# A change to a kernel

A Trainium2 kernel in Tile for eight cores. Each change is traced through the code before it is run; then its result is given, and at the end why.

## The inputs

From the reference program:

~~~python
D_MODEL = 2048
BATCH = 1
SEQ = 512
DEPTH = 1
D_MIX = D_MODEL
WIDTH_A = D_MIX // 2
WIDTH_B = D_MIX - WIDTH_A
CHUNK = 128
HEADS_A = 8
DH_A = WIDTH_A // HEADS_A
HEADS_B = 16
DH_B = WIDTH_B // HEADS_B
Q_BLOCK = 128
EPS = 1e-6
SPLIT_SIZES = (WIDTH_A, WIDTH_A, WIDTH_A, WIDTH_B, WIDTH_B, WIDTH_B, WIDTH_B, HEADS_B)
D_IN = sum(SPLIT_SIZES)
kernel_name = "hybrid_gmlp_forgetting_attn_block"
_drawn_inputs = setup_float32
def setup_float32(seed: int = 0) -> dict:
    key = jax.random.key(0)
    ks = jax.random.split(key, 16)
    f32 = jnp.float32
    nrm = lambda k, shape: jax.random.normal(k, shape, dtype=f32)
    row_scale = (1.0 / jnp.sqrt(jnp.arange(1, CHUNK + 1, dtype=f32)))[None, None, :, None]
    b_f = jnp.linspace(1.0, 5.0, HEADS_B, dtype=f32)[None, :] + 0.1 * nrm(ks[11], (DEPTH, HEADS_B))
    return {
        "x": nrm(ks[0], (BATCH, SEQ, D_MODEL)),
        "c": nrm(ks[1], (BATCH, D_MODEL)),
        "norm_g": 1.0 + 0.1 * nrm(ks[2], (DEPTH, D_MODEL)),
        "w_ada": nrm(ks[3], (DEPTH, D_MODEL, 3 * D_MODEL)) * D_MODEL ** -0.5,
        "b_ada": 0.01 * nrm(ks[4], (DEPTH, 3 * D_MODEL)),
        "w_in": nrm(ks[5], (DEPTH, D_MODEL, D_IN)) * D_MODEL ** -0.5,
        "ln_v_g": 1.0 + 0.1 * nrm(ks[6], (DEPTH, WIDTH_A)),
        "ln_v_b": 0.01 * nrm(ks[7], (DEPTH, WIDTH_A)),
        "w_s": nrm(ks[8], (DEPTH, HEADS_A, CHUNK, CHUNK)) * row_scale,
        "b_s": 1.0 + 0.1 * nrm(ks[9], (DEPTH, HEADS_A, CHUNK)),
        "b_f": b_f,
        "w_out": nrm(ks[10], (DEPTH, D_MIX, D_MODEL)) * D_MIX ** -0.5,
        "final_g": 1.0 + 0.1 * nrm(ks[12], (D_MODEL,)),
    }
def setup_float32(seed=0):
    import zlib
    import numpy as np
    out = dict(_drawn_inputs(seed))
    spreads = {}
    factors = {'b_ada': 4.974, 'ln_v_b': 8.0}
    for name, (base, spread) in spreads.items():
        noise = np.random.default_rng([zlib.crc32(name.encode()), seed]).standard_normal(out[name].shape)
        drawn = base * np.exp(spread * noise) if base else spread * noise
        out[name] = __import__('jax').numpy.asarray(drawn.astype(out[name].dtype))
    for name, factor in factors.items():
        out[name] = (out[name] * factor).astype(out[name].dtype)
    return out
def setup_inputs():
    return {k: jnp.asarray(v).astype(jnp.bfloat16) for k, v in setup_float32(0).items()}
~~~

## The kernel

This version passes the check below.

~~~python
from contextlib import ExitStack
from concourse import mybir
import concourse.bass as bass
bf = mybir.dt.bfloat16
f32 = mybir.dt.float32
i32 = mybir.dt.int32
ACT = mybir.ActivationFunctionType
ALU = mybir.AluOpType
AX = mybir.AxisListType
ET = mybir.EngineType
PS = bass.MemoryType.PSUM
EPS = 1e-6
NEG = -1.0e30
def input_shard_spec():
    r = ("core_a", "core_b", "hbm")
    return {
        "c": (None, r),
        "w_ada": (None, r, None),
        "ln_v_g": (None, r),
        "ln_v_b": (None, r),
        "w_s": (None, r, None, None),
        "b_s": (None, r, None),
        "b_f": (None, r),
        "w_out": (None, None, r),
        "final_g": (r,),
    }
def kernel(tc, ins, outs):
    nc = tc.nc
    x, c, w_ada, b_ada, w_in = ins["x"], ins["c"], ins["w_ada"], ins["b_ada"], ins["w_in"]
    out = outs[0]
    V, S, T, G, D = nc.vector, nc.scalar, nc.tensor, nc.gpsimd, nc.sync
    dep = lambda a, b: tc.add_manual_dep(
        a.ins, b.ins.name, mybir.DependencyInfo(mybir.DependencyClass.Sync, mybir.DependencyReason.DATA), reason="order")
    with ExitStack() as es:
        sb = es.enter_context(tc.tile_pool(name="sb", bufs=1))
        rot = es.enter_context(tc.tile_pool(name="rot", bufs=2))
        pz = es.enter_context(tc.tile_pool(name="pz", bufs=4, space=PS))
        pq = es.enter_context(tc.tile_pool(name="pq", bufs=2, space=PS))
        pt = es.enter_context(tc.tile_pool(name="pt", bufs=1, space=PS))
        pm = es.enter_context(tc.tile_pool(name="pm", bufs=1, space=PS))
        def t(shape, dt, name):
            return sb.tile(shape, dt, name=name)
        modr = [t([128, 8, 16], f32, f"modr{s}") for s in range(2)]
        xq = [t([128, 4, 8, 64], bf, f"xq{q}") for q in range(4)]
        str_ = t([128, 8, 8], f32, "statr")
        gr = t([128, 8, 2], f32, "gater")
        yr = [t([128, 8, 2, 128], bf, f"yr{i}") for i in range(4)]
        fr = [t([128, 8, 129], f32, f"fr{i}") for i in range(4)]
        ident = t([128, 128], bf, "ident")
        G.memset(ident[:], 0.0)
        G.affine_select(out=ident[:], in_=ident[:], compare_op=ALU.not_equal, fill=1.0, base=0,
                        pattern=[[-1, 128]], channel_multiplier=1)
        eps = t([128, 1], f32, "eps")
        G.memset(eps[:], EPS)
        ones = t([128, 128], f32, "ones")
        G.memset(ones[:], 1.0)
        triu = t([128, 128], f32, "triu")
        G.affine_select(out=triu[:], in_=ones[:], compare_op=ALU.is_ge, fill=0.0, base=0,
                        pattern=[[1, 128]], channel_multiplier=-1)
        mneg = t([128, 128], bf, "mneg")
        G.memset(mneg[:], 0.0)
        G.affine_select(out=mneg[:], in_=mneg[:], compare_op=ALU.is_ge, fill=NEG, base=0,
                        pattern=[[-1, 128]], channel_multiplier=1)
        idf = t([128, 128], f32, "idf")
        G.tensor_copy(out=idf[:], in_=ident[:])
        qa = t([128, 4, 2, 68], bf, "qa")
        ka = t([128, 4, 2, 68], bf, "ka")
        G.memset(qa[:], 1.0)
        scr = t([128, 4], f32, "scr")
        es.enter_context(nc.allow_low_precision(reason="bf16 data path"))
        cc = es.enter_context(tc.collective(
            replica_groups=[list(range(8))],
            shared_outs=[b[:] for b in (*modr, *xq, str_, gr, *yr, *fr)], sems=16))
        sems = list(cc.sems)
        def bcast(o, i, **kw):
            s = sems.pop(0)
            n = cc.remote_dma_broadcast_einops(o, i, remote_sem=s, **kw)
            cc.wait_inc(s, n, acquire=[o])
        es.enter_context(tc.manual_schedule(engines={ET.PE, ET.Activation, ET.DVE, ET.SP}))
        chain = []
        def load(o, i, gate=3):
            d = D.dma_start(out=o, in_=i)
            if len(chain) >= gate:
                dep(d, chain[-gate])
            chain.append(d)
            return d
        pidS = S.partition_id()
        xown = t([64, 2048], bf, "xown")
        S.dma_start(out=xown[:], in_=x[0, bass.ds(pidS * 64, 64), :])
        S.activation(out=scr[:, 0:1], in_=eps[:], func=ACT.Gelu)
        pack = t([66, 128], bf, "pack")
        wada = [t([128, 2, 2, 1024], bf, f"wada{s}") for s in range(2)]
        wadg = t([128, 2, 2048], bf, "wadg")
        ada_src = w_ada[0, :, 0:4096].rearrange("(k p) (g h c) -> p h k g c", p=128, g=2, h=2)
        load(wada[0][:, 0, 0], ada_src[:, 0, 0, 0], 99)
        D.dma_start(out=pack[64:66, :], in_=c[0, :].rearrange("(k p) -> k p", p=128))
        D.dma_start(out=pack[0:48, :], in_=b_ada[0, :].rearrange("(k p) -> k p", p=128))
        D.dma_start(out=pack[48:64, :], in_=ins["norm_g"][0, :].rearrange("(k p) -> k p", p=128))
        load(wada[0][:, 0, 1], ada_src[:, 0, 0, 1], 99)
        load(wada[0][:, 1], ada_src[:, 0, 1], 99)
        pid = D.partition_id()
        w1 = t([128, 16, 386], bf, "w1")
        w2 = t([128, 16, 512], bf, "w2")
        wsrc = w_in[0, :, 0:7168].rearrange("(k p) (g c) -> p k g c", p=128, c=1024)[:, :, :, bass.ds(pid * 128, 128)]
        fsrc = w_in[0, :, bass.ds(pid * 2 + 7168, 2)].rearrange("(k p) c -> p k c", p=128)
        def ld1(k, n):
            for i, g in enumerate((1, 3, 4)):
                load(w1[:, k:k + n, i * 128:(i + 1) * 128], wsrc[:, k:k + n, g])
        def ld2(k, n):
            for i, g in enumerate((0, 2, 5, 6)):
                load(w2[:, k:k + n, i * 128:(i + 1) * 128], wsrc[:, k:k + n, g])
        load(w1[:, :, 384:386], fsrc)
        ld1(0, 4)
        load(wada[1][:, 0], ada_src[:, 1, 0])
        load(wada[1][:, 1], ada_src[:, 1, 1])
        ld1(4, 4)
        ld1(8, 4)
        ld1(12, 4)
        ld2(0, 4)
        ld2(4, 4)
        ld2(8, 4)
        ld2(12, 4)
        bsT = t([128, 1], bf, "bsT")
        lng = t([128, 128], bf, "lng")
        lnb = t([128, 128], bf, "lnb")
        bfb = t([128, 2], bf, "bfb")
        wsn = t([128, 128], bf, "wsn")
        fgb = t([128, 256], bf, "fgb")
        S.dma_start(out=bfb[:], in_=ins["b_f"][0, :].unsqueeze(0).to_broadcast([128, 2]))
        S.dma_start(out=wsn[:], in_=ins["w_s"][0, 0])
        S.dma_start(out=bsT[:], in_=ins["b_s"][0, 0, :].unsqueeze(1))
        bgb = t([128, 256], bf, "bgb")
        wo = t([128, 16, 256], bf, "wo")
        xs = t([128, 4, 256], bf, "xs")
        load(wadg[:], w_ada[0, :, 4096:6144].rearrange("(k p) c -> p k c", p=128))
        load(bgb[:], b_ada[0, bass.ds(pid * 256 + 4096, 256)].unsqueeze(0).to_broadcast([128, 256]))
        load(lng[:], ins["ln_v_g"][0, :].unsqueeze(0).to_broadcast([128, 128]))
        load(lnb[:], ins["ln_v_b"][0, :].unsqueeze(0).to_broadcast([128, 128]))
        load(wo[:, 0:8], ins["w_out"][0, 0:1024].rearrange("(k p) c -> p k c", p=128))
        load(wo[:, 8:16], ins["w_out"][0, 1024:2048].rearrange("(k p) c -> p k c", p=128))
        load(xs[:], x[0, :, bass.ds(pid * 256, 256)].rearrange("(n p) c -> p n c", p=128))
        load(fgb[:], ins["final_g"][:].unsqueeze(0).to_broadcast([128, 256]))
        ps = pt.tile([128, 68], bf, name="t")
        T.transpose(out=ps[:, 0:66], in_=pack[:], identity=ident[0:66, 0:66])
        packT = t([128, 66], f32, "packT")
        V.tensor_copy(out=packT[:], in_=ps[:, 0:66])
        th = t([128, 2], f32, "th")
        ch = t([128, 2], f32, "ch")
        cO = t([128, 2], bf, "cO")
        S.activation(out=th[:], in_=packT[:, 64:66], func=ACT.Tanh, scale=0.5)
        V.tensor_scalar(out=ch[:], in0=packT[:, 64:66], scalar1=0.5, scalar2=None, op0=ALU.mult)
        V.scalar_tensor_tensor(out=cO[:], in0=th[:], scalar=1.0, in1=ch[:], op0=ALU.add, op1=ALU.mult)
        def rsqrt_neg(y, v, p, n, tag):
            h = t([p, n], f32, tag + "h")
            w = t([p, n], f32, tag + "w")
            V.tensor_scalar(out=y.bitcast(i32), in0=v.bitcast(i32), scalar1=1, scalar2=None, op0=ALU.arith_shift_right)
            V.tensor_scalar(out=y.bitcast(i32), in0=y.bitcast(i32), scalar1=-1, scalar2=0x5F3759DF,
                            op0=ALU.mult, op1=ALU.add)
            V.tensor_scalar(out=h[:], in0=v, scalar1=0.5, scalar2=None, op0=ALU.mult)
            for _ in range(3):
                V.tensor_tensor(out=w[:], in0=y, in1=y, op=ALU.mult)
                V.tensor_tensor(out=w[:], in0=w[:], in1=h[:], op=ALU.mult)
                V.scalar_tensor_tensor(out=y, in0=w[:], scalar=-1.5, in1=y, op0=ALU.add, op1=ALU.mult)
        sq = t([64, 2048], bf, "sq")
        ssum = t([64, 2], f32, "ssum")
        S.activation(out=sq[:, 0:1024], in_=xown[:, 0:1024], func=ACT.Square, accum_out=ssum[:, 0:1])
        V.scalar_tensor_tensor(out=sq[:, 1024:2048], in0=xown[:, 1024:2048], scalar=1.0, in1=xown[:, 1024:2048],
                               op0=ALU.mult, op1=ALU.mult, accum_out=ssum[:, 1:2])
        ms_ = t([64, 1], f32, "ms_")
        rst = t([64, 1], f32, "rst")
        V.tensor_tensor(out=ms_[:], in0=ssum[:, 0:1], in1=ssum[:, 1:2], op=ALU.add)
        V.tensor_scalar(out=ms_[:], in0=ms_[:], scalar1=1.0 / 2048, scalar2=EPS, op0=ALU.mult, op1=ALU.add)
        rsqrt_neg(rst[:], ms_[:], 64, 1, "n0")
        xn = t([64, 2048], bf, "xn")
        xnT = t([128, 16, 64], bf, "xnT")
        for q in range(4):
            V.tensor_scalar(out=xn[:, q * 512:(q + 1) * 512], in0=xown[:, q * 512:(q + 1) * 512],
                            scalar1=rst[:], scalar2=-1.0, op0=ALU.mult, op1=ALU.mult)
            ps = pq.tile([128, 4, 64], bf, name="q")
            for k in range(4):
                T.transpose(out=ps[:, k, :], in_=xn[:, (q * 4 + k) * 128:(q * 4 + k + 1) * 128],
                            identity=ident[0:64, 0:64])
            S.copy(out=xnT[:, q * 4:(q + 1) * 4, :], in_=ps[:])
            bcast(xq[q][:], xnT[:, q * 4:(q + 1) * 4, :], repeat="R p k t -> S p k R t")
        hT = t([128, 16, 512], bf, "hT")
        aco = t([128, 16], f32, "aco")
        sco = t([128, 16], f32, "sco")
        def gemv(s):
            gp = pt.tile([128, 16], f32, name="t")
            for g in range(2):
                for j in range(8):
                    col = g * 8 + j
                    for kk in range(2):
                        T.matmul(out=gp[:, col:col + 1], lhsT=wada[s][:, kk, g, j * 128:(j + 1) * 128],
                                 rhs=cO[:, kk:kk + 1], start=(kk == 0), stop=(kk == 1))
            ms = t([128, 16], f32, f"ms{s}")
            S.copy(out=ms[:], in_=gp[:])
            bcast(modr[s][:], ms[:], repeat="R p f -> S p R f")
        def coef(s):
            red = t([128, 16], f32, f"red{s}")
            V.tensor_reduce(out=red[:], in_=modr[s][:].rearrange("p r f -> p f r"), axis=AX.X, op=ALU.add)
            sl = slice(s * 8, s * 8 + 8)
            V.tensor_tensor(out=sco[:, sl], in0=red[:, 0:8], in1=packT[:, s * 8:8 + s * 8], op=ALU.add)
            V.scalar_tensor_tensor(out=aco[:, sl], in0=red[:, 8:16], scalar=1.0, in1=packT[:, 16 + s * 8:24 + s * 8],
                                   op0=ALU.add, op1=ALU.add)
            V.tensor_tensor(out=aco[:, sl], in0=aco[:, sl], in1=packT[:, 48 + s * 8:56 + s * 8], op=ALU.mult)
        def make_h(k):
            V.tensor_scalar(out=hT[:, k, :], in0=xq[k // 4][:, k % 4].rearrange("p r t -> p (r t)"),
                            scalar1=aco[:, k:k + 1], scalar2=sco[:, k:k + 1], op0=ALU.mult, op1=ALU.add)
        gemv(0)
        coef(0)
        for k in range(8):
            make_h(k)
        z1 = [pz.tile([128, 512], f32, name="z") for _ in range(4)]
        def p1(k, n):
            T.matmul(out=z1[n][:, 0:386], lhsT=hT[:, k, n * 128:(n + 1) * 128], rhs=w1[:, k, :],
                     start=(k == 0), stop=(k == 15))
        for k in range(4):
            for n in range(4):
                p1(k, n)
        gemv(1)
        coef(1)
        for k in range(8, 16):
            make_h(k)
        for k in range(4, 12):
            for n in range(4):
                p1(k, n)
        wsT = t([128, 128], bf, "wsT")
        ps = pt.tile([128, 128], bf, name="t")
        T.transpose(out=ps[:], in_=wsn[:], identity=ident[:])
        V.tensor_copy(out=wsT[:], in_=ps[:])
        G.affine_select(out=wsT[:], in_=wsT[:], compare_op=ALU.is_ge, fill=0.0, base=0,
                        pattern=[[1, 128]], channel_multiplier=-1)
        va = t([128, 4, 128], f32, "va")
        vb = t([128, 4, 128], bf, "vb")
        st = t([128, 8], f32, "st")
        vsq = t([128, 128], bf, "vsq")
        fz = t([128, 4, 2], f32, "fz")
        for n in range(4):
            for k in range(12, 16):
                p1(k, n)
            V.tensor_tensor(out=fz[:, n], in0=z1[n][:, 384:386], in1=bfb[:], op=ALU.add)
            S.activation(out=va[:, n], in_=z1[n][:, 0:128], func=ACT.Gelu, accum_out=st[:, n:n + 1])
            V.tensor_scalar(out=qa[:, n, :, 0:64], in0=z1[n][:, 128:256].rearrange("p (h d) -> p h d", h=2),
                            scalar1=0.125, scalar2=None, op0=ALU.mult)
            S.copy(out=ka[:, n, :, 0:64], in_=z1[n][:, 256:384].rearrange("p (h d) -> p h d", h=2))
            V.scalar_tensor_tensor(out=vsq[:], in0=va[:, n], scalar=1.0, in1=va[:, n], op0=ALU.mult, op1=ALU.mult,
                                   accum_out=st[:, 4 + n:5 + n])
        bcast(str_[:], st[:], repeat="R p f -> S p R f")
        z2 = {}
        def p2(k, n):
            if n not in z2:
                z2[n] = pz.tile([128, 512], f32, name="z")
            T.matmul(out=z2[n][:], lhsT=hT[:, k, n * 128:(n + 1) * 128], rhs=w2[:, k, :],
                     start=(k == 0), stop=(k == 15))
        def pair(*ks):
            for k in ks:
                p2(k, 0)
                p2(k, 1)
        fa = t([128, 8], f32, "fa")
        S.activation(out=fa[:], in_=fz[:].rearrange("p n h -> p (n h)"), func=ACT.Softplus, scale=-1.0)
        S.activation(out=scr[:, 1:2], in_=eps[:], func=ACT.Exp)
        qT = t([67, 2, 512], bf, "qT")
        kT = t([67, 2, 512], bf, "kT")
        def tr(src, dst, h, eng):
            ps = pt.tile([128, 512], bf, name="t")
            for n in range(4):
                T.transpose(out=ps[0:67, n * 128:(n + 1) * 128], in_=src[:, n, h, 0:67], identity=ident[:])
            eng(out=dst[:, h, :], in_=ps[0:67, :])
        pair(0, 1, 2)
        tr(qa, qT, 0, V.tensor_copy)
        pair(3)
        tr(qa, qT, 1, V.tensor_copy)
        Fp = pm.tile([128, 512], f32, name="m")
        T.matmul(out=Fp[:, 0:8], lhsT=triu[:], rhs=fa[:], start=True, stop=False, skip_group_check=True)
        for m in range(3):
            T.matmul(out=Fp[:, 2 * m + 2:8], lhsT=ones[:],
                     rhs=fa[:, 2 * m:2 * m + 2].unsqueeze(1).to_broadcast([128, 3 - m, 2]),
                     start=False, stop=(m == 2), skip_group_check=True)
        nF = t([128, 4, 2], f32, "nF")
        Fv = Fp[:, 0:8].rearrange("p (n h) -> p n h", h=2)
        V.tensor_copy(out=ka[:, :, :, 64], in_=Fv)
        V.tensor_tensor(out=nF[:], in0=Fv, in1=ka[:, :, :, 64], op=ALU.subtract)
        V.tensor_copy(out=ka[:, :, :, 65], in_=nF[:])
        V.tensor_tensor(out=ka[:, :, :, 66], in0=nF[:], in1=ka[:, :, :, 65], op=ALU.subtract)
        pair(4)
        tr(ka, kT, 0, V.tensor_copy)
        pair(5)
        tr(ka, kT, 1, S.copy)
        PT = {}
        rs = {}
        Pt = {}
        def score(n, h):
            L = (n + 1) * 128
            sp = pq.tile([128, 512], f32, name="q")
            T.matmul(out=sp[:, 0:L], lhsT=qT[:, h, n * 128:L], rhs=kT[:, h, 0:L], start=True, stop=False,
                     skip_group_check=True)
            T.matmul(out=sp[:, n * 128:L], lhsT=ident[:], rhs=mneg[:], start=False, stop=True,
                     skip_group_check=True)
            nm = rot.tile([128, 1], f32, name="nm")
            V.tensor_reduce(out=nm[:], in_=sp[:, 0:L], axis=AX.X, op=ALU.max, negate=True)
            P = Pt[n, h] = rot.tile([128, 512], bf, name="P")
            r = rs[n, h] = t([128, 1], f32, f"rs{n}{h}")
            S.activation(out=P[:, 0:L], in_=sp[:, 0:L], func=ACT.Exp, bias=nm[:], accum_out=r[:])
        def ptr(n, h):
            L = (n + 1) * 128
            P, r = Pt[n, h], rs[n, h]
            ptp = pt.tile([128, 512], bf, name="t")
            for m in range(n + 1):
                T.transpose(out=ptp[:, m * 128:(m + 1) * 128], in_=P[:, m * 128:(m + 1) * 128], identity=ident[:])
            p = PT[n, h] = t([128, 512], bf, f"PT{n}{h}")
            (S.copy if h else V.tensor_copy)(out=p[:, 0:L], in_=ptp[:, 0:L])
            V.reciprocal(out=r[:], in_=r[:])
        units = [(n, h) for n in range(4) for h in range(2)]
        pair(6)
        score(*units[0])
        for i in range(1, 8):
            pair(6 + i)
            score(*units[i])
            ptr(*units[i - 1])
        pair(14)
        ptr(*units[7])
        pair(15)
        S.activation(out=scr[:, 2:3], in_=eps[:], func=ACT.Gelu)
        sr = t([128, 8], f32, "sr")
        mu = t([128, 4], f32, "mu")
        var = t([128, 4], f32, "var")
        rv = t([128, 4], f32, "rv")
        vl = t([128, 4, 128], bf, "vl")
        V.tensor_reduce(out=sr[:], in_=str_[:].rearrange("p r f -> p f r"), axis=AX.X, op=ALU.add)
        V.tensor_scalar(out=mu[:], in0=sr[:, 0:4], scalar1=1.0 / 1024, scalar2=None, op0=ALU.mult)
        V.tensor_tensor(out=var[:], in0=mu[:], in1=mu[:], op=ALU.mult)
        V.scalar_tensor_tensor(out=var[:], in0=sr[:, 4:8], scalar=1.0 / 1024, in1=var[:], op0=ALU.mult, op1=ALU.subtract)
        V.tensor_scalar(out=var[:], in0=var[:], scalar1=0.0, scalar2=EPS, op0=ALU.max, op1=ALU.add)
        rsqrt_neg(rv[:], var[:], 128, 4, "n1")
        V.tensor_scalar(out=rv[:], in0=rv[:], scalar1=-1.0, scalar2=None, op0=ALU.mult)
        for n in range(4):
            V.tensor_scalar(out=va[:, n], in0=va[:, n], scalar1=mu[:, n:n + 1], scalar2=rv[:, n:n + 1],
                            op0=ALU.subtract, op1=ALU.mult)
        G.tensor_tensor(out=va[:], in0=va[:], in1=lng[:].unsqueeze(1).to_broadcast([128, 4, 128]), op=ALU.mult)
        G.tensor_tensor(out=vl[:], in0=va[:], in1=lnb[:].unsqueeze(1).to_broadcast([128, 4, 128]), op=ALU.add)
        bs2 = t([128, 1], f32, "bs2")
        V.tensor_copy(out=bs2[:], in_=bsT[:])
        mx = t([128, 512], f32, "mx")
        ob = t([128, 4, 128], f32, "ob")
        yT = [t([128, 2, 128], bf, f"yT{n}") for n in range(4)]
        ys = [t([128, 256], bf, f"y{n}") for n in range(4)]
        sgs = {}
        def ev(n):
            z = z2[n]
            V.tensor_copy(out=vb[:, n], in_=z[:, 256:384])
            tg = rot.tile([128, 2, 128], f32, name="tg")
            gu = t([128, 128], f32, f"gu{n}")
            sg = t([128, 2, 128], f32, f"sg{n}")
            zz = z[:].rearrange("p (g c) -> p g c", c=128)[:, 1:4:2]
            S.activation(out=tg[:], in_=zz, func=ACT.Tanh, scale=0.5)
            S.activation(out=gu[:], in_=z[:, 0:128], func=ACT.Gelu)
            V.scalar_tensor_tensor(out=sg[:], in0=tg[:], scalar=1.0, in1=zz, op0=ALU.add, op1=ALU.mult)
            sgs[n] = (gu, sg)
        def ya(n):
            gu, sg = sgs[n]
            V.tensor_tensor(out=gu[:], in0=gu[:], in1=mx[:, n * 128:(n + 1) * 128], op=ALU.mult)
            V.tensor_tensor(out=ys[n][:, 0:128], in0=gu[:], in1=sg[:, 0], op=ALU.mult)
        def pv(n):
            o = pm.tile([128, 512], f32, name="m")
            for h in range(2):
                for m in range(n + 1):
                    T.matmul(out=o[:, h * 64:(h + 1) * 64], lhsT=PT[n, h][:, m * 128:(m + 1) * 128],
                             rhs=vb[:, m, h * 64:(h + 1) * 64], start=(m == 0), stop=(m == n))
            for h in range(2):
                V.tensor_scalar(out=ob[:, n, h * 64:(h + 1) * 64], in0=o[:, h * 64:(h + 1) * 64],
                                scalar1=rs[n, h][:], scalar2=0.5, op0=ALU.mult, op1=ALU.mult)
            V.tensor_tensor(out=ys[n][:, 128:256], in0=ob[:, n], in1=sgs[n][1][:, 1], op=ALU.mult)
        def ytr(n):
            ps = pt.tile([128, 256], bf, name="t")
            for a in range(2):
                T.transpose(out=ps[:, a * 128:(a + 1) * 128], in_=ys[n][:, a * 128:(a + 1) * 128], identity=ident[:])
            V.tensor_copy(out=yT[n][:], in_=ps[:].rearrange("p (a t) -> p a t", a=2))
            bcast(yr[n][:], yT[n][:], repeat="R p a t -> S p R a t")
        ev(0)
        ev(1)
        for k in range(3):
            p2(k, 2)
        mp = pq.tile([128, 512], f32, name="q")
        for n in range(4):
            T.matmul(out=mp[:, n * 128:(n + 1) * 128], lhsT=wsT[:], rhs=vl[:, n], start=True, stop=True)
        V.tensor_scalar(out=mx[:], in0=mp[:], scalar1=bs2[:], scalar2=0.5, op0=ALU.add, op1=ALU.mult)
        ya(0)
        for k in range(3, 6):
            p2(k, 2)
        pv(0)
        ya(1)
        for k in range(6, 9):
            p2(k, 2)
        pv(1)
        ytr(0)
        for k in range(9, 13):
            p2(k, 2)
        ytr(1)
        for k in range(13, 16):
            p2(k, 2)
        ev(2)
        ya(2)
        gp = pt.tile([128, 16], f32, name="t")
        for j in range(16):
            for kk in range(2):
                T.matmul(out=gp[:, j:j + 1], lhsT=wadg[:, kk, j * 128:(j + 1) * 128],
                         rhs=cO[:, kk:kk + 1], start=(kk == 0), stop=(kk == 1))
        gms = t([128, 16], f32, "gms")
        S.copy(out=gms[:], in_=gp[:])
        bcast(gr[:], gms[:], rearrange="R p (S j) -> S p R j")
        for k in range(0, 4):
            p2(k, 3)
        pv(2)
        for k in range(4, 8):
            p2(k, 3)
        ytr(2)
        gsum = t([128, 2], f32, "gsum")
        V.tensor_reduce(out=gsum[:], in_=gr[:].rearrange("p r f -> p f r"), axis=AX.X, op=ALU.add)
        dg = t([128, 2, 128], f32, "dg")
        for j in range(2):
            V.tensor_scalar(out=dg[:, j], in0=idf[:], scalar1=gsum[:, j:j + 1], scalar2=None, op0=ALU.mult)
        for k in range(8, 12):
            p2(k, 3)
        grow = pm.tile([128, 512], f32, name="m")
        for j in range(2):
            T.matmul(out=grow[:, j * 128:(j + 1) * 128], lhsT=ones[:], rhs=dg[:, j], start=True, stop=True)
        gate = t([128, 256], f32, "gate")
        V.tensor_tensor(out=gate[:], in0=grow[:, 0:256], in1=bgb[:], op=ALU.add)
        wog = t([128, 16, 256], bf, "wog")
        for k in range(12, 16):
            p2(k, 3)
        ev(3)
        for i in range(0, 16, 4):
            (V if i < 8 else G).tensor_tensor(out=wog[:, i:i + 4], in0=wo[:, i:i + 4],
                                              in1=gate[:].unsqueeze(1).to_broadcast([128, 4, 256]), op=ALU.mult)
        ya(3)
        S.activation(out=scr[:, 3:4], in_=eps[:], func=ACT.Sqrt)
        ops = {}
        def oproj(n, js):
            if n not in ops:
                ops[n] = pz.tile([128, 512], f32, name="z")
            for j in js:
                T.matmul(out=ops[n][:, 0:256], lhsT=yr[n][:, j % 8, j // 8, :], rhs=wog[:, j, :], start=(j == 0), stop=False)
            if js[-1] == 15:
                T.matmul(out=ops[n][:, 0:256], lhsT=ident[:], rhs=xs[:, n], start=False, stop=True)
        def oev(n):
            op = ops[n]
            snd = rot.tile([128, 129], f32, name="snd")
            junk = rot.tile([128, 256], f32, name="junk")
            S.activation(out=junk[:], in_=op[:, 0:256], func=ACT.Square, accum_out=snd[:, 128:129])
            V.tensor_tensor(out=snd[:, 0:128].bitcast(bf), in0=op[:, 0:256], in1=fgb[:], op=ALU.mult)
            bcast(fr[n][:], snd[:], repeat="R p f -> S p R f")
        def fin(n):
            sst = rot.tile([128, 1], f32, name="sst")
            V.tensor_reduce(out=sst[:], in_=fr[n][:, :, 128:129].rearrange("p r f -> p (r f)"), axis=AX.X, op=ALU.add)
            S.activation(out=sst[:], in_=sst[:], func=ACT.Sqrt, scale=1.0 / 2048, bias=eps[:])
            V.reciprocal(out=sst[:], in_=sst[:])
            o = rot.tile([128, 8, 256], bf, name="o")
            V.tensor_scalar(out=o[:], in0=fr[n][:, :, 0:128].bitcast(bf), scalar1=sst[:], scalar2=None, op0=ALU.mult)
            D.dma_start(out=out[0, n * 128:(n + 1) * 128, :], in_=o[:].rearrange("p r c -> p (r c)"))
        oproj(0, range(0, 4))
        pv(3)
        oproj(0, range(4, 8))
        ytr(3)
        oproj(0, range(8, 16))
        oev(0)
        oproj(1, range(16))
        oev(1)
        fin(0)
        oproj(2, range(16))
        oev(2)
        fin(1)
        oproj(3, range(16))
        oev(3)
        fin(2)
        fin(3)
~~~

## The check

Each version is built for the chip and then run in the instruction-level simulator with its race detector on. The run must end, and the outputs must be finite and agree with the reference within bounds. A version can fail by a data race, a semaphore race, a deadlock, NaN or inf, wrong values, a read of memory that it has not written, or a refusal by the build. The simulator fills memory that was never written with NaN and refuses most reads of bytes that still belong to an earlier tile. Tile gives a tile its slot at its first write; tiles of one tag take their slots in the order in which the code first writes them, while other ready work may be reordered; a deadlock over slots is found when the kernel is built.

## Change 1, to the kernel above

~~~diff
--- before.py
+++ after.py
@@ -34,13 +34,14 @@
     with ExitStack() as es:
         sb = es.enter_context(tc.tile_pool(name="sb", bufs=1))
         rot = es.enter_context(tc.tile_pool(name="rot", bufs=2))
+        rot3 = es.enter_context(tc.tile_pool(name="rot3", bufs=3))
         pz = es.enter_context(tc.tile_pool(name="pz", bufs=4, space=PS))
         pq = es.enter_context(tc.tile_pool(name="pq", bufs=2, space=PS))
         pt = es.enter_context(tc.tile_pool(name="pt", bufs=1, space=PS))
         pm = es.enter_context(tc.tile_pool(name="pm", bufs=1, space=PS))
         def t(shape, dt, name):
             return sb.tile(shape, dt, name=name)
-        modr = [t([128, 8, 16], f32, f"modr{s}") for s in range(2)]
+        modr = [t([128, 9, 16], f32, f"modr{s}") for s in range(2)]
         xq = [t([128, 4, 8, 64], bf, f"xq{q}") for q in range(4)]
         str_ = t([128, 8, 8], f32, "statr")
         gr = t([128, 8, 2], f32, "gater")
@@ -63,14 +64,14 @@
                         pattern=[[-1, 128]], channel_multiplier=1)
         idf = t([128, 128], f32, "idf")
         G.tensor_copy(out=idf[:], in_=ident[:])
-        qa = t([128, 4, 2, 68], bf, "qa")
-        ka = t([128, 4, 2, 68], bf, "ka")
-        G.memset(qa[:], 1.0)
+        qka = t([128, 4, 2, 2, 68], bf, "qka")
+        qa, ka = qka[:, :, 0], qka[:, :, 1]
+        G.memset(qa, 8.0)
         scr = t([128, 4], f32, "scr")
         es.enter_context(nc.allow_low_precision(reason="bf16 data path"))
         cc = es.enter_context(tc.collective(
             replica_groups=[list(range(8))],
-            shared_outs=[b[:] for b in (*modr, *xq, str_, gr, *yr, *fr)], sems=16))
+            shared_outs=[*[b[:, 0:8] for b in modr]] + [b[:] for b in (*xq, str_, gr, *yr, *fr)], sems=16))
         sems = list(cc.sems)
         def bcast(o, i, **kw):
             s = sems.pop(0)
@@ -84,21 +85,27 @@
                 dep(d, chain[-gate])
             chain.append(d)
             return d
-        pidS = S.partition_id()
+        pid = D.partition_id()
         xown = t([64, 2048], bf, "xown")
-        S.dma_start(out=xown[:], in_=x[0, bass.ds(pidS * 64, 64), :])
-        S.activation(out=scr[:, 0:1], in_=eps[:], func=ACT.Gelu)
-        pack = t([66, 128], bf, "pack")
+        D.dma_start(out=xown[:], in_=x[0, bass.ds(pid * 64, 64), :])
+        cc2 = t([128, 2], bf, "cc2")
+        pack = t([64, 128], bf, "pack")
         wada = [t([128, 2, 2, 1024], bf, f"wada{s}") for s in range(2)]
         wadg = t([128, 2, 2048], bf, "wadg")
         ada_src = w_ada[0, :, 0:4096].rearrange("(k p) (g h c) -> p h k g c", p=128, g=2, h=2)
-        load(wada[0][:, 0, 0], ada_src[:, 0, 0, 0], 99)
-        D.dma_start(out=pack[64:66, :], in_=c[0, :].rearrange("(k p) -> k p", p=128))
+        S.dma_start(out=wada[0][:, 0, 0], in_=ada_src[:, 0, 0, 0])
+        S.dma_start(out=cc2[:], in_=c[0, :].rearrange("(k p) -> p k", p=128))
+        S.dma_start(out=wada[0][:, 0, 1], in_=ada_src[:, 0, 0, 1])
+        S.activation(out=scr[:, 0:1], in_=eps[:], func=ACT.Gelu)
+        load(wada[0][:, 1], ada_src[:, 0, 1])
         D.dma_start(out=pack[0:48, :], in_=b_ada[0, :].rearrange("(k p) -> k p", p=128))
         D.dma_start(out=pack[48:64, :], in_=ins["norm_g"][0, :].rearrange("(k p) -> k p", p=128))
-        load(wada[0][:, 0, 1], ada_src[:, 0, 0, 1], 99)
-        load(wada[0][:, 1], ada_src[:, 0, 1], 99)
-        pid = D.partition_id()
+        bsT = t([128, 1], bf, "bsT")
+        lng = t([128, 128], bf, "lng")
+        lnb = t([128, 128], bf, "lnb")
+        bfb = t([128, 2], bf, "bfb")
+        wsn = t([128, 128], bf, "wsn")
+        fgb = t([128, 256], bf, "fgb")
         w1 = t([128, 16, 386], bf, "w1")
         w2 = t([128, 16, 512], bf, "w2")
         wsrc = w_in[0, :, 0:7168].rearrange("(k p) (g c) -> p k g c", p=128, c=1024)[:, :, :, bass.ds(pid * 128, 128)]
@@ -113,78 +120,67 @@
         ld1(0, 4)
         load(wada[1][:, 0], ada_src[:, 1, 0])
         load(wada[1][:, 1], ada_src[:, 1, 1])
+        load(bfb[:], ins["b_f"][0, :].unsqueeze(0).to_broadcast([128, 2]))
         ld1(4, 4)
         ld1(8, 4)
+        load(wsn[:], ins["w_s"][0, 0])
+        load(bsT[:], ins["b_s"][0, 0, :].unsqueeze(1))
         ld1(12, 4)
         ld2(0, 4)
         ld2(4, 4)
         ld2(8, 4)
         ld2(12, 4)
-        bsT = t([128, 1], bf, "bsT")
-        lng = t([128, 128], bf, "lng")
-        lnb = t([128, 128], bf, "lnb")
-        bfb = t([128, 2], bf, "bfb")
-        wsn = t([128, 128], bf, "wsn")
-        fgb = t([128, 256], bf, "fgb")
-        S.dma_start(out=bfb[:], in_=ins["b_f"][0, :].unsqueeze(0).to_broadcast([128, 2]))
-        S.dma_start(out=wsn[:], in_=ins["w_s"][0, 0])
-        S.dma_start(out=bsT[:], in_=ins["b_s"][0, 0, :].unsqueeze(1))
         bgb = t([128, 256], bf, "bgb")
         wo = t([128, 16, 256], bf, "wo")
         xs = t([128, 4, 256], bf, "xs")
-        load(wadg[:], w_ada[0, :, 4096:6144].rearrange("(k p) c -> p k c", p=128))
         load(bgb[:], b_ada[0, bass.ds(pid * 256 + 4096, 256)].unsqueeze(0).to_broadcast([128, 256]))
         load(lng[:], ins["ln_v_g"][0, :].unsqueeze(0).to_broadcast([128, 128]))
         load(lnb[:], ins["ln_v_b"][0, :].unsqueeze(0).to_broadcast([128, 128]))
+        load(wadg[:], w_ada[0, :, 4096:6144].rearrange("(k p) c -> p k c", p=128))
         load(wo[:, 0:8], ins["w_out"][0, 0:1024].rearrange("(k p) c -> p k c", p=128))
         load(wo[:, 8:16], ins["w_out"][0, 1024:2048].rearrange("(k p) c -> p k c", p=128))
         load(xs[:], x[0, :, bass.ds(pid * 256, 256)].rearrange("(n p) c -> p n c", p=128))
         load(fgb[:], ins["final_g"][:].unsqueeze(0).to_broadcast([128, 256]))
-        ps = pt.tile([128, 68], bf, name="t")
-        T.transpose(out=ps[:, 0:66], in_=pack[:], identity=ident[0:66, 0:66])
-        packT = t([128, 66], f32, "packT")
-        V.tensor_copy(out=packT[:], in_=ps[:, 0:66])
         th = t([128, 2], f32, "th")
         ch = t([128, 2], f32, "ch")
         cO = t([128, 2], bf, "cO")
-        S.activation(out=th[:], in_=packT[:, 64:66], func=ACT.Tanh, scale=0.5)
-        V.tensor_scalar(out=ch[:], in0=packT[:, 64:66], scalar1=0.5, scalar2=None, op0=ALU.mult)
+        S.activation(out=th[:], in_=cc2[:], func=ACT.Tanh, scale=0.5)
+        V.tensor_scalar(out=ch[:], in0=cc2[:], scalar1=0.5, scalar2=None, op0=ALU.mult)
         V.scalar_tensor_tensor(out=cO[:], in0=th[:], scalar=1.0, in1=ch[:], op0=ALU.add, op1=ALU.mult)
-        def rsqrt_neg(y, v, p, n, tag):
-            h = t([p, n], f32, tag + "h")
-            w = t([p, n], f32, tag + "w")
-            V.tensor_scalar(out=y.bitcast(i32), in0=v.bitcast(i32), scalar1=1, scalar2=None, op0=ALU.arith_shift_right)
-            V.tensor_scalar(out=y.bitcast(i32), in0=y.bitcast(i32), scalar1=-1, scalar2=0x5F3759DF,
-                            op0=ALU.mult, op1=ALU.add)
-            V.tensor_scalar(out=h[:], in0=v, scalar1=0.5, scalar2=None, op0=ALU.mult)
-            for _ in range(3):
-                V.tensor_tensor(out=w[:], in0=y, in1=y, op=ALU.mult)
-                V.tensor_tensor(out=w[:], in0=w[:], in1=h[:], op=ALU.mult)
-                V.scalar_tensor_tensor(out=y, in0=w[:], scalar=-1.5, in1=y, op0=ALU.add, op1=ALU.mult)
-        sq = t([64, 2048], bf, "sq")
+        S.activation(out=scr[:, 1:2], in_=eps[:], func=ACT.Sqrt)
+        xn = t([64, 2048], bf, "xn")
+        sq = xn
         ssum = t([64, 2], f32, "ssum")
-        S.activation(out=sq[:, 0:1024], in_=xown[:, 0:1024], func=ACT.Square, accum_out=ssum[:, 0:1])
-        V.scalar_tensor_tensor(out=sq[:, 1024:2048], in0=xown[:, 1024:2048], scalar=1.0, in1=xown[:, 1024:2048],
+        rst = t([64, 1], f32, "rst")
+        h0 = 1088
+        S.activation(out=sq[:, 0:h0], in_=xown[:, 0:h0], func=ACT.Square, accum_out=ssum[:, 0:1])
+        V.scalar_tensor_tensor(out=sq[:, h0:2048], in0=xown[:, h0:2048], scalar=1.0, in1=xown[:, h0:2048],
                                op0=ALU.mult, op1=ALU.mult, accum_out=ssum[:, 1:2])
-        ms_ = t([64, 1], f32, "ms_")
-        rst = t([64, 1], f32, "rst")
-        V.tensor_tensor(out=ms_[:], in0=ssum[:, 0:1], in1=ssum[:, 1:2], op=ALU.add)
-        V.tensor_scalar(out=ms_[:], in0=ms_[:], scalar1=1.0 / 2048, scalar2=EPS, op0=ALU.mult, op1=ALU.add)
-        rsqrt_neg(rst[:], ms_[:], 64, 1, "n0")
-        xn = t([64, 2048], bf, "xn")
+        V.tensor_scalar(out=ssum[:, 1:2], in0=ssum[:, 1:2], scalar1=1.0 / 2048, scalar2=EPS, op0=ALU.mult, op1=ALU.add)
+        S.activation(out=rst[:], in_=ssum[:, 0:1], func=ACT.Sqrt, scale=1.0 / 2048, bias=ssum[:, 1:2])
+        V.reciprocal(out=rst[:], in_=rst[:])
+        packT = t([128, 64], f32, "packT")
+        ps = pt.tile([128, 64], bf, name="t")
+        T.transpose(out=ps[:], in_=pack[:], identity=ident[0:64, 0:64])
         xnT = t([128, 16, 64], bf, "xnT")
-        for q in range(4):
+        def own(q):
             V.tensor_scalar(out=xn[:, q * 512:(q + 1) * 512], in0=xown[:, q * 512:(q + 1) * 512],
-                            scalar1=rst[:], scalar2=-1.0, op0=ALU.mult, op1=ALU.mult)
-            ps = pq.tile([128, 4, 64], bf, name="q")
+                            scalar1=rst[:], scalar2=None, op0=ALU.mult)
+            pp = pq.tile([128, 4, 64], bf, name="q")
             for k in range(4):
-                T.transpose(out=ps[:, k, :], in_=xn[:, (q * 4 + k) * 128:(q * 4 + k + 1) * 128],
+                T.transpose(out=pp[:, k, :], in_=xn[:, (q * 4 + k) * 128:(q * 4 + k + 1) * 128],
                             identity=ident[0:64, 0:64])
-            S.copy(out=xnT[:, q * 4:(q + 1) * 4, :], in_=ps[:])
+            return pp
+        def own2(q, pp):
+            V.tensor_tensor(out=xnT[:, q * 4:(q + 1) * 4, :], in0=pp[:],
+                            in1=packT[:, 48 + q * 4:52 + q * 4].unsqueeze(2).to_broadcast([128, 4, 64]), op=ALU.mult)
             bcast(xq[q][:], xnT[:, q * 4:(q + 1) * 4, :], repeat="R p k t -> S p k R t")
         hT = t([128, 16, 512], bf, "hT")
-        aco = t([128, 16], f32, "aco")
-        sco = t([128, 16], f32, "sco")
+        asc = t([128, 2, 16], f32, "asc")
+        for s in range(2):
+            G.tensor_copy(out=modr[s][:, 8, 0:8], in_=packT[:, s * 8:8 + s * 8])
+            G.tensor_scalar(out=modr[s][:, 8, 8:16], in0=packT[:, 16 + s * 8:24 + s * 8], scalar1=1.0, scalar2=None,
+                            op0=ALU.add)
         def gemv(s):
             gp = pt.tile([128, 16], f32, name="t")
             for g in range(2):
@@ -195,19 +191,22 @@
                                  rhs=cO[:, kk:kk + 1], start=(kk == 0), stop=(kk == 1))
             ms = t([128, 16], f32, f"ms{s}")
             S.copy(out=ms[:], in_=gp[:])
-            bcast(modr[s][:], ms[:], repeat="R p f -> S p R f")
+            bcast(modr[s][:, 0:8], ms[:], repeat="R p f -> S p R f")
         def coef(s):
-            red = t([128, 16], f32, f"red{s}")
-            V.tensor_reduce(out=red[:], in_=modr[s][:].rearrange("p r f -> p f r"), axis=AX.X, op=ALU.add)
-            sl = slice(s * 8, s * 8 + 8)
-            V.tensor_tensor(out=sco[:, sl], in0=red[:, 0:8], in1=packT[:, s * 8:8 + s * 8], op=ALU.add)
-            V.scalar_tensor_tensor(out=aco[:, sl], in0=red[:, 8:16], scalar=1.0, in1=packT[:, 16 + s * 8:24 + s * 8],
-                                   op0=ALU.add, op1=ALU.add)
-            V.tensor_tensor(out=aco[:, sl], in0=aco[:, sl], in1=packT[:, 48 + s * 8:56 + s * 8], op=ALU.mult)
+            V.tensor_reduce(out=asc[:, s], in_=modr[s][:].rearrange("p r f -> p f r"), axis=AX.X, op=ALU.add)
         def make_h(k):
             V.tensor_scalar(out=hT[:, k, :], in0=xq[k // 4][:, k % 4].rearrange("p r t -> p (r t)"),
-                            scalar1=aco[:, k:k + 1], scalar2=sco[:, k:k + 1], op0=ALU.mult, op1=ALU.add)
+                            scalar1=asc[:, k // 8, 8 + k % 8:9 + k % 8], scalar2=asc[:, k // 8, k % 8:k % 8 + 1], op0=ALU.mult, op1=ALU.add)
         gemv(0)
+        p0 = own(0)
+        V.tensor_copy(out=packT[:], in_=ps[:])
+        own2(0, p0)
+        p1_ = own(1)
+        own2(1, p1_)
+        p2_ = own(2)
+        own2(2, p2_)
+        p3_ = own(3)
+        own2(3, p3_)
         coef(0)
         for k in range(8):
             make_h(k)
@@ -236,16 +235,15 @@
         st = t([128, 8], f32, "st")
         vsq = t([128, 128], bf, "vsq")
         fz = t([128, 4, 2], f32, "fz")
+        S.activation(out=scr[:, 0:1], in_=eps[:], func=ACT.Gelu)
         for n in range(4):
             for k in range(12, 16):
                 p1(k, n)
             V.tensor_tensor(out=fz[:, n], in0=z1[n][:, 384:386], in1=bfb[:], op=ALU.add)
             S.activation(out=va[:, n], in_=z1[n][:, 0:128], func=ACT.Gelu, accum_out=st[:, n:n + 1])
-            V.tensor_scalar(out=qa[:, n, :, 0:64], in0=z1[n][:, 128:256].rearrange("p (h d) -> p h d", h=2),
-                            scalar1=0.125, scalar2=None, op0=ALU.mult)
-            S.copy(out=ka[:, n, :, 0:64], in_=z1[n][:, 256:384].rearrange("p (h d) -> p h d", h=2))
-            V.scalar_tensor_tensor(out=vsq[:], in0=va[:, n], scalar=1.0, in1=va[:, n], op0=ALU.mult, op1=ALU.mult,
-                                   accum_out=st[:, 4 + n:5 + n])
+            V.tensor_copy(out=qka[:, n, :, :, 0:64],
+                          in_=z1[n][:, 128:384].rearrange("p (g h d) -> p g h d", g=2, h=2))
+            S.activation(out=vsq[:], in_=va[:, n], func=ACT.Square, accum_out=st[:, 4 + n:5 + n])
         bcast(str_[:], st[:], repeat="R p f -> S p R f")
         z2 = {}
         def p2(k, n):
@@ -262,15 +260,18 @@
         S.activation(out=scr[:, 1:2], in_=eps[:], func=ACT.Exp)
         qT = t([67, 2, 512], bf, "qT")
         kT = t([67, 2, 512], bf, "kT")
-        def tr(src, dst, h, eng):
+        def tr(src, h):
             ps = pt.tile([128, 512], bf, name="t")
             for n in range(4):
                 T.transpose(out=ps[0:67, n * 128:(n + 1) * 128], in_=src[:, n, h, 0:67], identity=ident[:])
-            eng(out=dst[:, h, :], in_=ps[0:67, :])
+            if src is qa:
+                V.tensor_scalar(out=qT[:, h, :], in0=ps[0:67, :], scalar1=0.125, scalar2=None, op0=ALU.mult)
+            else:
+                (S.copy if h else V.tensor_copy)(out=kT[:, h, :], in_=ps[0:67, :])
         pair(0, 1, 2)
-        tr(qa, qT, 0, V.tensor_copy)
+        tr(qa, 0)
         pair(3)
-        tr(qa, qT, 1, V.tensor_copy)
+        tr(qa, 1)
         Fp = pm.tile([128, 512], f32, name="m")
         T.matmul(out=Fp[:, 0:8], lhsT=triu[:], rhs=fa[:], start=True, stop=False, skip_group_check=True)
         for m in range(3):
@@ -284,9 +285,9 @@
         V.tensor_copy(out=ka[:, :, :, 65], in_=nF[:])
         V.tensor_tensor(out=ka[:, :, :, 66], in0=nF[:], in1=ka[:, :, :, 65], op=ALU.subtract)
         pair(4)
-        tr(ka, kT, 0, V.tensor_copy)
+        tr(ka, 0)
         pair(5)
-        tr(ka, kT, 1, S.copy)
+        tr(ka, 1)
         PT = {}
         rs = {}
         Pt = {}
@@ -297,9 +298,9 @@
                      skip_group_check=True)
             T.matmul(out=sp[:, n * 128:L], lhsT=ident[:], rhs=mneg[:], start=False, stop=True,
                      skip_group_check=True)
-            nm = rot.tile([128, 1], f32, name="nm")
+            nm = t([128, 1], f32, f"nm{n}{h}")
             V.tensor_reduce(out=nm[:], in_=sp[:, 0:L], axis=AX.X, op=ALU.max, negate=True)
-            P = Pt[n, h] = rot.tile([128, 512], bf, name="P")
+            P = Pt[n, h] = rot3.tile([128, 512], bf, name="P")
             r = rs[n, h] = t([128, 1], f32, f"rs{n}{h}")
             S.activation(out=P[:, 0:L], in_=sp[:, 0:L], func=ACT.Exp, bias=nm[:], accum_out=r[:])
         def ptr(n, h):
@@ -311,34 +312,53 @@
             p = PT[n, h] = t([128, 512], bf, f"PT{n}{h}")
             (S.copy if h else V.tensor_copy)(out=p[:, 0:L], in_=ptp[:, 0:L])
             V.reciprocal(out=r[:], in_=r[:])
+        sr = t([128, 8], f32, "sr")
+        mu = t([128, 4], f32, "mu")
+        var = t([128, 4], f32, "var")
+        rv = t([128, 4], f32, "rv")
+        hv = t([128, 4], f32, "hv")
+        wv = t([128, 4], f32, "wv")
+        vl = t([128, 4, 128], bf, "vl")
+        def ln_a():
+            V.tensor_reduce(out=sr[:], in_=str_[:].rearrange("p r f -> p f r"), axis=AX.X, op=ALU.add)
+            G.tensor_scalar(out=mu[:], in0=sr[:, 0:4], scalar1=1.0 / 1024, scalar2=None, op0=ALU.mult)
+            G.tensor_tensor(out=var[:], in0=mu[:], in1=mu[:], op=ALU.mult)
+            G.tensor_scalar(out=hv[:], in0=sr[:, 4:8], scalar1=1.0 / 1024, scalar2=None, op0=ALU.mult)
+            G.tensor_tensor(out=var[:], in0=hv[:], in1=var[:], op=ALU.subtract)
+            G.tensor_scalar(out=var[:], in0=var[:], scalar1=0.0, scalar2=EPS, op0=ALU.max, op1=ALU.add)
+        def ln_b():
+            V.tensor_scalar(out=rv[:].bitcast(i32), in0=var[:].bitcast(i32), scalar1=1, scalar2=None,
+                            op0=ALU.arith_shift_right)
+            V.tensor_scalar(out=rv[:].bitcast(i32), in0=rv[:].bitcast(i32), scalar1=-1, scalar2=0x5F3759DF,
+                            op0=ALU.mult, op1=ALU.add)
+            G.tensor_scalar(out=hv[:], in0=var[:], scalar1=-0.5, scalar2=None, op0=ALU.mult)
+            for _ in range(3):
+                G.tensor_tensor(out=wv[:], in0=rv[:], in1=rv[:], op=ALU.mult)
+                G.tensor_tensor(out=wv[:], in0=wv[:], in1=hv[:], op=ALU.mult)
+                G.tensor_scalar(out=wv[:], in0=wv[:], scalar1=1.5, scalar2=None, op0=ALU.add)
+                G.tensor_tensor(out=rv[:], in0=rv[:], in1=wv[:], op=ALU.mult)
+            for n in range(4):
+                G.tensor_scalar(out=va[:, n], in0=va[:, n], scalar1=mu[:, n:n + 1], scalar2=rv[:, n:n + 1],
+                                op0=ALU.subtract, op1=ALU.mult)
+            G.tensor_tensor(out=va[:], in0=va[:], in1=lng[:].unsqueeze(1).to_broadcast([128, 4, 128]), op=ALU.mult)
+            G.tensor_tensor(out=vl[:], in0=va[:], in1=lnb[:].unsqueeze(1).to_broadcast([128, 4, 128]), op=ALU.add)
         units = [(n, h) for n in range(4) for h in range(2)]
+        score(*units[0])
+        ln_a()
         pair(6)
-        score(*units[0])
-        for i in range(1, 8):
-            pair(6 + i)
+        score(*units[1])
+        for i in range(2, 8):
+            pair(5 + i)
             score(*units[i])
-            ptr(*units[i - 1])
+            ptr(*units[i - 2])
+            if i == 4:
+                ln_b()
+        pair(13)
+        ptr(*units[6])
         pair(14)
         ptr(*units[7])
         pair(15)
         S.activation(out=scr[:, 2:3], in_=eps[:], func=ACT.Gelu)
-        sr = t([128, 8], f32, "sr")
-        mu = t([128, 4], f32, "mu")
-        var = t([128, 4], f32, "var")
-        rv = t([128, 4], f32, "rv")
-        vl = t([128, 4, 128], bf, "vl")
-        V.tensor_reduce(out=sr[:], in_=str_[:].rearrange("p r f -> p f r"), axis=AX.X, op=ALU.add)
-        V.tensor_scalar(out=mu[:], in0=sr[:, 0:4], scalar1=1.0 / 1024, scalar2=None, op0=ALU.mult)
-        V.tensor_tensor(out=var[:], in0=mu[:], in1=mu[:], op=ALU.mult)
-        V.scalar_tensor_tensor(out=var[:], in0=sr[:, 4:8], scalar=1.0 / 1024, in1=var[:], op0=ALU.mult, op1=ALU.subtract)
-        V.tensor_scalar(out=var[:], in0=var[:], scalar1=0.0, scalar2=EPS, op0=ALU.max, op1=ALU.add)
-        rsqrt_neg(rv[:], var[:], 128, 4, "n1")
-        V.tensor_scalar(out=rv[:], in0=rv[:], scalar1=-1.0, scalar2=None, op0=ALU.mult)
-        for n in range(4):
-            V.tensor_scalar(out=va[:, n], in0=va[:, n], scalar1=mu[:, n:n + 1], scalar2=rv[:, n:n + 1],
-                            op0=ALU.subtract, op1=ALU.mult)
-        G.tensor_tensor(out=va[:], in0=va[:], in1=lng[:].unsqueeze(1).to_broadcast([128, 4, 128]), op=ALU.mult)
-        G.tensor_tensor(out=vl[:], in0=va[:], in1=lnb[:].unsqueeze(1).to_broadcast([128, 4, 128]), op=ALU.add)
         bs2 = t([128, 1], f32, "bs2")
         V.tensor_copy(out=bs2[:], in_=bsT[:])
         mx = t([128, 512], f32, "mx")
@@ -385,22 +405,6 @@
         for n in range(4):
             T.matmul(out=mp[:, n * 128:(n + 1) * 128], lhsT=wsT[:], rhs=vl[:, n], start=True, stop=True)
         V.tensor_scalar(out=mx[:], in0=mp[:], scalar1=bs2[:], scalar2=0.5, op0=ALU.add, op1=ALU.mult)
-        ya(0)
-        for k in range(3, 6):
-            p2(k, 2)
-        pv(0)
-        ya(1)
-        for k in range(6, 9):
-            p2(k, 2)
-        pv(1)
-        ytr(0)
-        for k in range(9, 13):
-            p2(k, 2)
-        ytr(1)
-        for k in range(13, 16):
-            p2(k, 2)
-        ev(2)
-        ya(2)
         gp = pt.tile([128, 16], f32, name="t")
         for j in range(16):
             for kk in range(2):
@@ -409,31 +413,51 @@
         gms = t([128, 16], f32, "gms")
         S.copy(out=gms[:], in_=gp[:])
         bcast(gr[:], gms[:], rearrange="R p (S j) -> S p R j")
-        for k in range(0, 4):
-            p2(k, 3)
-        pv(2)
-        for k in range(4, 8):
-            p2(k, 3)
-        ytr(2)
+        ya(0)
+        for k in range(3, 5):
+            p2(k, 2)
+        pv(0)
+        ya(1)
+        for k in range(5, 7):
+            p2(k, 2)
+        pv(1)
+        for k in range(7, 9):
+            p2(k, 2)
+        ytr(0)
+        for k in range(9, 12):
+            p2(k, 2)
+        ytr(1)
         gsum = t([128, 2], f32, "gsum")
         V.tensor_reduce(out=gsum[:], in_=gr[:].rearrange("p r f -> p f r"), axis=AX.X, op=ALU.add)
         dg = t([128, 2, 128], f32, "dg")
         for j in range(2):
             V.tensor_scalar(out=dg[:, j], in0=idf[:], scalar1=gsum[:, j:j + 1], scalar2=None, op0=ALU.mult)
-        for k in range(8, 12):
-            p2(k, 3)
+        for k in range(12, 16):
+            p2(k, 2)
         grow = pm.tile([128, 512], f32, name="m")
         for j in range(2):
             T.matmul(out=grow[:, j * 128:(j + 1) * 128], lhsT=ones[:], rhs=dg[:, j], start=True, stop=True)
         gate = t([128, 256], f32, "gate")
         V.tensor_tensor(out=gate[:], in0=grow[:, 0:256], in1=bgb[:], op=ALU.add)
-        wog = t([128, 16, 256], bf, "wog")
-        for k in range(12, 16):
+        wog = wo
+        def wmul(e, i, n):
+            e.tensor_tensor(out=wog[:, i:i + n], in0=wo[:, i:i + n],
+                            in1=gate[:].unsqueeze(1).to_broadcast([128, n, 256]), op=ALU.mult)
+        ev(2)
+        ya(2)
+        for k in range(0, 5):
+            p2(k, 3)
+        pv(2)
+        for i in range(0, 8, 2):
+            wmul(G, 8 + i, 2)
+        for k in range(5, 9):
+            p2(k, 3)
+        ytr(2)
+        for i in range(0, 8, 2):
+            wmul(V, i, 2)
+        for k in range(9, 16):
             p2(k, 3)
         ev(3)
-        for i in range(0, 16, 4):
-            (V if i < 8 else G).tensor_tensor(out=wog[:, i:i + 4], in0=wo[:, i:i + 4],
-                                              in1=gate[:].unsqueeze(1).to_broadcast([128, 4, 256]), op=ALU.mult)
         ya(3)
         S.activation(out=scr[:, 3:4], in_=eps[:], func=ACT.Sqrt)
         ops = {}
@@ -459,11 +483,10 @@
             o = rot.tile([128, 8, 256], bf, name="o")
             V.tensor_scalar(out=o[:], in0=fr[n][:, :, 0:128].bitcast(bf), scalar1=sst[:], scalar2=None, op0=ALU.mult)
             D.dma_start(out=out[0, n * 128:(n + 1) * 128, :], in_=o[:].rearrange("p r c -> p (r c)"))
-        oproj(0, range(0, 4))
+        oproj(0, range(0, 8))
         pv(3)
-        oproj(0, range(4, 8))
+        oproj(0, range(8, 16))
         ytr(3)
-        oproj(0, range(8, 16))
         oev(0)
         oproj(1, range(16))
         oev(1)
~~~

### Trace

1. Hunks, in order.
   - Pools: new SBUF pool `rot3` (3 slots). `modr` grows to `[128, 9, 16]`.
   - `qa`/`ka` become views of `qka`, and the fill is 8.0. `shared_outs` lists `b[:, 0:8]` of `modr`.
   - Loads: `pidS` goes, `xown` moves to SP, and `c` goes straight into `cc2`. `pack` shrinks to 64 rows, and small loads move within the chain.
   - Norm: `rsqrt_neg` goes in favour of Sqrt plus reciprocal. `sq` aliases `xn`, and `packT` is `[128, 64]`.
   - `own`/`own2` use pq tag "q". Row 8 of `modr` is filled by GpSimd. `coef` becomes one reduce into `asc`.
   - The `packT` copy now follows `gemv(0)`.
   - `qka` is evicted by one copy, and `vsq` moves to ScalarE. `tr` scales q by 0.125.
   - Scores: `nm` is no longer rotated, and `P` takes 3 slots. `ptr` trails by two. LayerNorm moves to `ln_a`/`ln_b`.
   - Tail: the gate gemv comes earlier, `wog = wo`, and `oproj(0)` is reordered around `ytr(3)`.

2. `qa`/`ka`: is the constant column right? `G.memset(qa, 8.0)` fills columns 64 to 67. `tr` multiplies rows 0 to 66 by 0.125, which gives 1.0 in rows 64 to 66 and q/8 in the rest. Columns 64 to 66 of `ka` are written by the three V lines from `Fp`, and 0 to 63 by the `qka` copy. `src is qa` compares the same view object. These values match the old ones.

3. Norm. `ssum[:, 1:2]` becomes s1/2048 + EPS, and `func=ACT.Sqrt, scale=1.0 / 2048, bias=ssum[:, 1:2]` gives sqrt((s0+s1)/2048 + EPS). The reciprocal is positive, and the old extra factor of -1.0 on the negated root is dropped too, so the sign agrees. The squares land in `xn`, and `own(q)` overwrites them later on V. Those are write-after-write pairs traced in the right order.

4. Modulation algebra. The old scale was (1 + red + b)·g and the shift was red + b. The new version multiplies `xnT` by g from `packT[:, 48:64]`, and the reduce over 9 rows adds b in row 8 and 1 + b in its upper half. `asc[:, s, 0:8]` is the shift and 8:16 the scale, and `make_h` indexes them so. The formula is right provided row 8 holds the right values.

5. Who writes `packT` before row 8 reads it? The lines in code order:
   - `packT = t([128, 64], f32, "packT")` is only the tile call.
   - `T.transpose(out=ps[:], in_=pack[:], identity=ident[0:64, 0:64])` writes PSUM, not `packT`.
   - `def own` and `def own2` execute nothing.
   - The loop `for s in range(2):` is at top level and runs at once. For s=0, `G.tensor_copy(out=modr[s][:, 8, 0:8], in_=packT[:, s * 8:8 + s * 8])` reads columns 0:8 and the next line reads 16:24. For s=1 the columns are 8:16 and 24:32.
   - Then come `def gemv`, `def coef`, `def make_h`, then `gemv(0)`, `p0 = own(0)`, and only then `V.tensor_copy(out=packT[:], in_=ps[:])`.

   That copy is the only write of `packT` in the file, and it is traced after four GpSimd reads.

6. Could dependency tracking still put the copy first? Dependencies come from the access history at trace time. When the G instructions are traced `packT` has no writer, so no read-after-write edge exists. The later V copy instead gains a write-after-read edge on the G reads. So even if V were slow or fast, the recorded order is read first, then write. The G reads therefore take bytes that nobody has written on every schedule. The tile has no slot either, since a slot comes with the first write, so the build or the simulator meets a read of an unwritten tile. Were it to run on, row 8 would be NaN, and `coef(0)` would carry it into `asc` and `hT`.

7. Slot order around the same place: does `gp` in `gemv(0)` deadlock on pt tag "t" with one slot? `ps` is held until `V.tensor_copy(out=packT[:], in_=ps[:])`. On V the instruction before it is the `xn` scaling of `own(0)`, which needs `rst` but no PE result after the transpose. PE sits at the gemv until V copies, then proceeds to the own(0) transposes. There is no cycle there. The write-after-read edge makes V wait for the G reads, which depend on nothing from V.

8. Other `packT` readers: `own2(0, p0)` is called after the copy, so columns 48:64 are good there.

9. pq in the prologue: `own` and `own2` alternate, at most one tile is live at a time, and two slots suffice. `own2` reads one PSUM input and one SBUF input on V, which is legal.

10. `P`: at i=2, units 0, 1 and 2 are live, filling three slots; `ptr(units[0])` then frees one before i=3. The last trip, i=7, holds 5, 6 and 7 and then releases 5. This closes.

11. LayerNorm on GpSimd. Every operand is SBUF. `hv` = -var/2 and `wv` = 1.5 - y²·var/2, so `rv` stays positive and the old final negation is rightly absent. The integer seed remains on V. `ln_b` runs at i=4, and `mp` reads `vl` later.

12. Tail. `oproj(0, range(8, 16))` before `ytr(3)` reads only `yr[0]`, filled by `ytr(0)`. `wog = wo` is multiplied in place by disjoint slices: G takes 8 to 15, V takes 0 to 7. Both precede the first `oproj`. On pm tag "m", `grow` is read by the `gate` line before `pv(2)` takes the slot. `gr` is broadcast well before `gsum`.

13. Weighing. The read of `packT` ahead of its only writer is certain on every schedule and comes early, before any output. Its nature is a read of memory that was never written. NaN in `hT` would be the downstream look of it, and a refusal at build over the unallocated tile is the other possible label. Nothing else examined fails. The forecast is a failure by that unwritten read.

Verdict before the run: it reads memory that it has not written, or goes out of bounds (chance of passing: 3 in 100).

### Result

The version read memory that it had not written, or went out of bounds.

~~~text
concourse.bass_interp.WorkerFailure: Worker process crashed during simulation: 1 (exit code 1), 2 (exit code 1), 3 (exit code 1), 4 (exit code 1), 5 (exit code 1), 6 (exit code 1), 7 (exit code 1), 8 (exit code 1)
Worker 1 raised RuntimeError: Attempt to read data for sbuf tensor packT_241 (id: 53) accessed memory that's uninitialized
(The other workers' errors are in this exception's `raised`, and on stderr.)
~~~

## Trying a fix

Step 5 found this fault: the uninitialized sbuf tensor `packT_241` of Worker 1 is its `packT`, and all eight workers crash because every core runs those lines. The row 8 loop has to follow the `packT` copy and precede `coef(0)`; moving it leaves the new V order intact.

~~~diff
--- before.py
+++ after.py
@@ -178,8 +178,4 @@
         hT = t([128, 16, 512], bf, "hT")
         asc = t([128, 2, 16], f32, "asc")
-        for s in range(2):
-            G.tensor_copy(out=modr[s][:, 8, 0:8], in_=packT[:, s * 8:8 + s * 8])
-            G.tensor_scalar(out=modr[s][:, 8, 8:16], in0=packT[:, 16 + s * 8:24 + s * 8], scalar1=1.0, scalar2=None,
-                            op0=ALU.add)
         def gemv(s):
             gp = pt.tile([128, 16], f32, name="t")
@@ -201,4 +197,8 @@
         p0 = own(0)
         V.tensor_copy(out=packT[:], in_=ps[:])
+        for s in range(2):
+            G.tensor_copy(out=modr[s][:, 8, 0:8], in_=packT[:, s * 8:8 + s * 8])
+            G.tensor_scalar(out=modr[s][:, 8, 8:16], in0=packT[:, 16 + s * 8:24 + s * 8], scalar1=1.0, scalar2=None,
+                            op0=ALU.add)
         own2(0, p0)
         p1_ = own(1)
~~~

The four GpSimd reads now come after the only write of `packT`, and both reduces in `coef` read row 8 after its writes. Row 8 lies outside the shared rows 0 to 7, so no remote write meets it. No tile or slot is added, and V waits on GpSimd only in `coef`, which closes no cycle. The remaining risk is a later fault that the early crash hid, in the LayerNorm on GpSimd or the in-place `wog`; the code shows none. Chance of passing: 88 in 100.

The patched version passed the check.

The pass bears out the order: both row 8 fills now depend on the `packT` copy, and the rest of the change agrees with the reference in the simulator; the patched version was not run on a chip. It cures the fault, adds no surplus order and gives up none of the change. "V waits on GpSimd only in `coef`" is false: in `ln_b`, V's shift of `var` waits on it too. No other place needs mending.

## Why change 1 failed

Tile's edges follow the access history: a read traced before any write has nothing to wait for, and the later copy can only be held behind it. Before the change, `V.tensor_copy(out=packT[:], in_=ps[:, 0:66])` preceded every reader.

A chip would be harmed too (not run): row 8 of `modr` would hold leftover bytes (plus 1.0 in its upper half) instead of `b_ada` terms, and `coef` adds it into every scale and shift.

The trace in hindsight. The forecast was right. Steps 5 and 6 decided it, and both hold. Two side statements are false. Step 1: "small loads move within the chain"; `bfb`, `wsn` and `bsT` were `S.dma_start` loads outside the chain and enter it. Step 12: "reads only `yr[0]`"; `oproj(0, range(8, 16))` also reads `wog`, and at `js[-1] == 15` `ident` and `xs`. Neither touches the cause. The result settles step 6's "the build or the simulator": the simulator reported it. The patched version's pass agrees with step 13 that nothing else fails.

To carry over. When a change adds readers of a tile or moves its write, check that nothing reads bytes of it before they are written, in the order in which the code runs: a top-level loop between function definitions runs where it stands, the body of a function where it is called.
